# A change to a kernel

A Trainium2 kernel in raw Bass. Each change is traced through the code before it is run; then its result is given, and at the end why.

## The inputs

From the reference program:

~~~python
D_MODEL = 1024
BATCH = 1
SEQ = 256
DEPTH = 1
M_HEADS = 4
M_V_WIDTH = 2 * D_MODEL
M_QK_WIDTH = D_MODEL
M_DV = M_V_WIDTH // M_HEADS
M_DK = M_QK_WIDTH // M_HEADS
M_CHUNK = 128
CONV_K = 4
A_HEADS = D_MODEL // 128
A_DH = 64
A_QK_WIDTH = A_HEADS * 2 * A_DH
A_V_WIDTH = A_HEADS * 2 * A_DH
Q_BLOCK = 128
REL_BUCKETS = 32
REL_MAX_DIST = 128
EPS = 1e-6
SPLITS = (M_QK_WIDTH, M_QK_WIDTH, M_V_WIDTH, M_V_WIDTH, M_V_WIDTH, M_HEADS, M_HEADS,
          A_QK_WIDTH, A_QK_WIDTH, A_V_WIDTH, A_V_WIDTH, D_MODEL, D_MODEL)
N_IN = 3 * M_QK_WIDTH - M_QK_WIDTH + 3 * M_V_WIDTH + 2 * M_HEADS + 2 * A_QK_WIDTH + 2 * A_V_WIDTH + 2 * D_MODEL
GRID_W = 64
CTX_LEN = 256
CONV_WIDTH = D_MODEL // 2
RET_HEADS = 4
RET_HEAD_DIM = (D_MODEL - CONV_WIDTH) // RET_HEADS
RET_WIDTH = RET_HEADS * RET_HEAD_DIM
MIX_WIDTH = CONV_WIDTH + RET_WIDTH
RET_CHUNK = 128
ROPE_BASE = 10000.0
N_EXPERTS = 16
EC_CAPACITY_FACTOR = 2
D_EXPERT = 2 * D_MODEL
RMS_EPS = 1e-6
GN_EPS = 1e-6
def setup_inputs(seed=0):
    out = dict(first_inputs(seed))
    for name, value in second_inputs(seed + 1).items():
        if name != "x":
            out[name + "_2"] = value
    return out
def setup_inputs(seed=0):
    import zlib
    import numpy as np
    out = dict(_drawn_inputs(seed))
    spreads = {}
    factors = {'conv_b': 8.0,
     'lam_q1': 8.0,
     'lam_q2': 8.0,
     'anorm_g': 3.077,
     'post_ffn_g_2': 4.016,
     'conv_b_2': 3.101,
     'ret_norm_g_2': 2.87,
     'b_router_2': 8.0}
    for name, (base, spread) in spreads.items():
        noise = np.random.default_rng([zlib.crc32(name.encode()), seed]).standard_normal(out[name].shape)
        drawn = base * np.exp(spread * noise) if base else spread * noise
        out[name] = __import__('jax').numpy.asarray(drawn.astype(out[name].dtype))
    for name, factor in factors.items():
        out[name] = (out[name] * factor).astype(out[name].dtype)
    return out
~~~

## The kernel

This version passes the check below. Parts that the changes do not touch are left out, as marked.

~~~python
from contextlib import ExitStack
import math
import numpy as np
import concourse.bass as bass
from concourse import mybir
F32 = mybir.dt.float32
F32R = mybir.dt.float32r
ALU = mybir.AluOpType
ACT = mybir.ActivationFunctionType
AX = mybir.AxisListType.X
P = 128
T = 256
NT = T // P
D = 1024
KD = D // P
W = 512
MH, MDV, MDK = 4, 512, 256
AH, ADH = 8, 64
RH, RD = 4, 128
NBUCKET, MAXDIST = 32, 128
NE, CAP, DE = 16, 32, 2048
# ... lines 22 to 29 left out
ROWS, COLS, CONST, EARLY, LATE = {}, {}, {}, {}, {}
# ... lines 31 to 36 left out
_lay(ROWS, ("final_g", D), ("ret_norm_g", W), ("b_router", NE), ("decay", 2 * RH), ("lam", 4 * ADH))
# ... lines 38 to 40 left out
_lay(CONST, ("ident", P), ("iota", P), ("causal", P))
# ... lines 42 to 44 left out
def constants():
    one = np.zeros((P, CONST["all"][1]), np.float32)
    def put(a, table, name, v):
        s, n = table[name]
        a[:v.shape[0], s:s + n] = v.reshape(v.shape[0], n)
    p, j = np.arange(P)[:, None], np.arange(P)[None, :]
    put(one, CONST, "ident", (p == j).astype(np.float32))
# ... lines 52 to 83 left out
SLOTS = (
# ... lines 85 to 143 left out
    after = {}
# ... lines 145 to 179 left out
        misc[5].append(f"HF{2 * h + 1}")
        if h == 3:
            break
    for q in range(4):
        misc[4 + q % 2].append(f"AF{q}")
    for q in range(4):
        misc[4 + q % 2].append(f"CF{q}")
    for q in range(4):
        misc[4 + q % 2].append(f"YF{q}")
    for q in range(4):
        misc[4 + q].append(f"XF{q}")
    misc[6].append("BR2")
    for q in range(2):
        misc[4 + q].append(f"QF{q}")
    for q in range(2):
        misc[4 + q].append(f"KF{q}")
    for q in range(2):
        misc[6 + q].append(f"ST{q}")
    for h in range(RH):
        misc[4 + h % 2].append(f"RS{h}")
    for q in range(2):
        misc[6 + q].append(f"RV{q}")
    for q in range(2):
        misc[4 + q].append(f"RF{q}")
    for t in range(NT):
        misc[6] += [f"H2F{t}0"]
        misc[7] += [f"H2F{t}1"]
        misc[4 + t] += [f"LG{t}"]
    for b in misc:
        uses[b] += misc[b]
    return uses
BANK_USES = _bank_uses()
USE = {name: (b, i) for b, names in BANK_USES.items() for i, name in enumerate(names)}
NCH = 12
E_FIRST = 12
E_PAIRS = 5
LAST_AT = (6, 2)
E_ORDER = (16, 0, 66, 82, "HT", 34, "ring2", "ring0", "WS0", "WS2", 50, 16)
E_PAIR_AT = (66, "ring0", "WS0", 34, 0)
E_PAIR_FREE = (4, 8, 10, 11, 12)
class Order:
    def __init__(self, e, own):
        self.e, self.own, self.n, self.counts, self.behind = e, own, 0, {}, None
    def mark(self, to):
        if to is None:
            self.n += 1
            return self.own, self.n
        if isinstance(to, tuple):
            return to
        self.counts[to.name] = self.counts.get(to.name, 0) + 1
        return to, self.counts[to.name]
def build(nc, dram, out):
    ctx = ExitStack()
    with ctx:
        sems = {}
        def S(name):
            if name not in sems:
                sems[name] = ctx.enter_context(nc.semaphore(name))
            return sems[name]
        FULL = [S(f"full{b}") for b in range(8)]
        FREE = [S(f"free{b}") for b in range(8)]
        def full(name):
            return FULL[USE[name][0]], USE[name][1] + 1
        def free(name):
            return FREE[USE[name][0]], USE[name][1] + 1
        MEM_AT = 16512
        RING_AT, WS_AT, HT_AT, X_AT, ARENA_AT, KEEP_AT = 0, 32, 64, 80, 88, 200
        named = [0]
        def buf(kb, *shape, dtype=F32):
            named[0] += 1
            n = int(np.prod(shape))
            v = nc.alloc_sbuf_tensor_at(f"b{named[0]}", [P, n], dtype, offset=MEM_AT + int(kb * 1024))[:, :]
            if len(shape) == 2:
                return v.rearrange("p (a b) -> p a b", a=shape[0])
            if len(shape) == 3:
                return v.rearrange("p (a b c) -> p a b c", a=shape[0], b=shape[1])
            return v
        def at(kb, *shape, dtype=F32):
            return buf(ARENA_AT + kb, *shape, dtype=dtype)
        kept = [0]
        def small(*shape, dtype=F32):
            n = int(np.prod(shape))
            v = buf(KEEP_AT + kept[0] / KB, *shape, dtype=dtype)
# ... lines 263 to 265 left out
        ps = ctx.enter_context(nc.psum_tensor("ps", [P, 8, W], F32))
# ... lines 267 to 273 left out
        wr, wr2 = small(KD, NE), small(KD, NE)
        SC2C, SH2C, SC8, SH8, brt1, brt2 = small(KD), small(KD), small(8), small(8), small(NE), small(NE)
        brt, table, lg, lgs, lt1, lt2 = small(NE), small(AH), small(2 * RH), small(2 * RH), small(2 * RH), small(2 * RH)
# ... lines 277 to 285 left out
        msq, hsq, mrs, osq = small(NT, 2), small(NT), small(NT), small(NT, 2)
        aff, rmax = small(NT, NE), small(NT)
# ... lines 288 to 295 left out
        ident, iota, causal = (part(const, CONST, n) for n in ("ident", "iota", "causal"))
# ... lines 297 to 304 left out
        QT, KT = at(0, KD, T), at(8, KD, T)
# ... lines 306 to 341 left out
        H2T = [at(98 + 4 * i, KD, P) for i in range(2)]
        ACC, FG2, GG2, FJ = buf(HT_AT, NT, D), buf(HT_AT, NT, D), buf(HT_AT + 8, D), [buf(HT_AT + 12 + 2 * i, W) for i in range(2)]
        HD, HTT, YS = at(98, W), at(100, 4, P), at(102, W)
        AFFR, Z, XS, XT, GT = at(106, NT, P), at(107, NT, P), at(108, T), at(109, 2, P), at(110, T)
        junk = [at(106 + i, T) for i in range(4)]
        E_AT = {"HT": HT_AT, "ring0": RING_AT, "ring2": RING_AT + 16, "WS0": WS_AT, "WS2": WS_AT + 16}
        EW = [buf(E_AT[w] if w in E_AT else ARENA_AT + w, 4096) for w in E_ORDER]
        EP = [buf(E_AT[w] if w in E_AT else ARENA_AT + w, 8192) for w in E_PAIR_AT]
        OPERAND = {"H": (HTH, HTL), "HM": (HMH, HML), "HA": (HAH, HAL), "Y": (YTH, YTL), "C": (CTH, CTL),
                   "H2": (HTH, HTL), "MIX": (MXH, MXL)}
        def operand_ready(kind, kp):
            if kind == "MIX":
                return free(f"RF{kp - 2}") if kp >= 2 else (S("v_mixc"), kp + 1)
            if kind in ("H", "C", "H2"):
                return S("v_mod"), {"H": 1, "C": 5, "H2": 9}[kind] + kp
            return free({"HM": "HF", "HA": "AF", "Y": "YF"}[kind] + str(kp))
        def half_done(g):
            s, kp, first, last, step = HALVES[g]
            return full(SLOTS[s][0] + "b") if last else (S("p_half"), HALF_COUNT[g])
        def ring_free(i):
            what, n = LOADS[i]
            if what == "w":
                return S("v_lo"), 2 * n + 2
            if n >= NADA_PE:
                return S("v_ada"), n - NADA_PE + 1
            return full("R1") if n == NADA_PE - 1 else (S("p_ada"), n + 1)
        def landed(what):
            i = LOAD_AT[what]
            return S(f"ring{i % RING}"), 16 * (i // RING + 1)
        def ada_chunk(a):
            if a < 8:
                return "w_ada_2", 0, 4, 1, a
            if a < 16:
                return "w_ada_2", 2 * D, 4, 1, a - 8
            if a < 20:
                return "w_ada", 2 * D, 2, 2, a - 16
            return "w_ada_2", 4 * D, 4, 1, a - 20
        def expert_weight(n):
            if n < E_FIRST:
                return EW[n], (S(f"ew{n}"), 16)
            m, g = (n - E_FIRST) // 2, n % 2
            return EP[m % E_PAIRS][:, g * 4096:(g + 1) * 4096], (S(f"ew{m % E_PAIRS}"), 16 * (m // E_PAIRS + 2))
        def pair_src(n):
            e_, c = n // NCH, n % NCH // 2
            if c < 4:
                w_ = dram["w_gate"] if c < 2 else dram["w_up"]
                return w_[e_, 512 * (c % 2):512 * (c % 2) + 512, :].rearrange("(p b) n -> p (b n)", b=4)
            return dram["w_down"][e_, 1024 * (c - 4):1024 * (c - 4) + 1024, :].rearrange("(p b) n -> p (b n)", b=8)
        def chunk_src(n):
            return pair_src(n)[:, n % 2 * 4096:(n % 2 + 1) * 4096]
        block = ctx.enter_context(nc.Block())
        @block.sync
        def _(e):
            e.dma_start(X, dram["x"].rearrange("(t p) d -> p t d", p=P)).then_inc(S("x_in"), 16)
            def ada0(i, k):
                for s in range(2):
                    c0 = s * D + i * W
                    src = dram["w_ada"][k * P:(k + 2) * P, c0:c0 + W].rearrange("(k p) n -> p k n", p=P)
                    e.dma_start(ADA0[:, i, k:k + 2, s * W:(s + 1) * W], src).then_inc(S(f"ada0_{i}_{k}"), 16)
            def ring_load(i):
                what, n = LOADS[i]
                if i >= RING:
                    e.wait_ge(*ring_free(i - RING))
                if what == "w":
                    s, kp = HALVES[2 * n][0:2]
                    _, _, w, c0, _ = SLOTS[s]
                    src = dram[w][kp * 2 * P:(kp * 2 + 4) * P, c0:c0 + W].rearrange("(k p) n -> p k n", p=P)
                    if i == 0:
                        e.dma_start(ring[0][:, 0:2], src[:, 0:2]).then_inc(S("w_first"), 16)
                        e.dma_start(ring[0][:, 2:4], src[:, 2:4]).then_inc(S("ring0"), 16)
                        return
                    e.dma_start(ring[i % RING], src).then_inc(S(f"ring{i % RING}"), 16)
                else:
                    w, c0, groups, kt, q = ada_chunk(n)
                    src = dram[w][q * kt * P:(q + 1) * kt * P, c0:c0 + groups * W].rearrange("(k p) n -> p k n", p=P)
# ... lines 417 to 452 left out
            pairs = (NE * NCH - E_FIRST) // 2
# ... lines 454 to 460 left out
            for q in range(4):
                bs = slice(2 * (q % 2), 2 * (q % 2) + 2)
                e.dma_start(last_to[:, bs, q // 2, :], last_from[:, bs, q // 2, :]).then_inc(S(f"ew{E_PAIRS + q}"), 16)
            e.wait_ge(S("v_out"), 1)
            e.dma_start(out[0:P, :], FG2[:, 0, :]).then_inc(S("out"), 16)
            for n in range(2):
                e.wait_ge(S("v_out"), n + 2)
                ns = slice(n * W, (n + 1) * W)
                e.dma_start(out[P:T, ns], FG2[:, 1, ns]).then_inc(S("out"), 16)
            e.wait_ge(S("out"), 3 * 16)
        @block.tensor
        def _(e):
# ... lines 473 to 480 left out
            def mm(o, lhsT, rhs, start, stop):
                return e.matmul(o, lhsT, rhs, start=start, stop=stop, skip_group_check=True)
            def flip(o, i):
                k = i.shape[0]
                return e.transpose(o, i, ident[0:k, 0:k])
# ... lines 486 to 491 left out
            def half(g, ts):
                s, kp, first, last, step = HALVES[g]
                name, kind, w, c0, of = SLOTS[s]
# ... lines 495 to 519 left out
                if kind == "N":
                    for t in ts:
                        bank, tok = pair_of(s)[t], slice(t * P, (t + 1) * P)
# ... lines 523 to 529 left out
                else:
                    for kk in range(2):
                        k = 2 * kp + kk
                        for j in range(4):
                            bank, js = pair_of(s)[j // 2], slice(j * P, (j + 1) * P)
# ... lines 535 to 542 left out
            def ada(a):
                w, c0, groups, kt, q = ada_chunk(a)
# ... lines 545 to 606 left out
            def attn_scores(h):
# ... lines 608 to 612 left out
                for m in range(2):
                    r = slice(ADH * m, ADH * (m + 1))
                    mm(ps[:, 4 + m, 0:T], QAT[r, h, P:T], KAT[r, h, :], True, True)
                for m in range(2):
                    r = slice(ADH * m, ADH * (m + 1))
# ... lines 618 to 634 left out
            def states(d):
# ... lines 636 to 638 left out
                for h in range(RH):
                    hs = slice(h * RD, (h + 1) * RD)
# ... lines 641 to 651 left out
            def ret_values(h):
# ... lines 653 to 660 left out
                hs = slice(h * RD, (h + 1) * RD)
# ... lines 662 to 669 left out
            def keep_clock(n, b=1):
                for _ in range(n):
                    mm(ps[:, b, P:T], ident, ident, True, True)
# ... lines 673 to 699 left out
            for g, ts in UNITS:
# ... lines 701 to 765 left out
                if (s, c) == (36, 0):
                    begin("BR2")
                    e.wait_ge(S("v_wr2"), 1)
                    for k in range(KD):
                        ins = mm(ps[0:1, 6, 0:NE], SH2C[:, k:k + 1], wr[:, k, :], k == 0, k == KD - 1)
# ... lines 771 to 797 left out
                    ret_values(2)
                if (s, c) == (41, 1):
                    ret_values(3)
                if (s, c) == (43, 2):
                    e.wait_ge(S("v_ry"), 1)
                    flip_pair("RF0", RY, 0)
                    flip_pair("RF1", RY, 2)
                for a in ADA_AT.get((s, c), ()):
                    if a < NADA_PE:
                        ada(a)
                if (s, c) in ADA_SUM:
                    ada_sum(ADA_SUM[s, c])
            def h2_flips(t):
                for g in range(2):
                    b = begin(f"H2F{t}{g}")
                    e.wait_ge(S("v_x2"), 2 * t + g + 1)
                    for k in range(4):
                        ins = flip(ps[:, b, k * P:(k + 1) * P], X[:, t, (4 * g + k) * P:(4 * g + k + 1) * P])
                    ins.then_inc(FULL[b], 1)
            def router(t, g):
                b = USE[f"LG{t}"][0]
                e.wait_ge(*free(f"H2F{t}{g}"))
                for k in range(4 * g, 4 * g + 4):
                    ins = mm(ps[:, b, 0:NE], H2T[t][:, k, :], wr2[:, k, :], k == 0, k == KD - 1)
                if g == 1:
                    ins.then_inc(FULL[b], 1)
            e.wait_ge(S("v_wr2"), 1)
            h2_flips(0)
            begin("LG0")
            keep_clock(2, 4)
            router(0, 0)
            router(0, 1)
            h2_flips(1)
            begin("LG1")
            keep_clock(2, 5)
# ... lines 833 to 849 stand in the diff
                    e.wait_ge(S("v_gt"), x)
                for t in range(NT):
                    ins = flip(ps[:, 1, T + t * P:T + (t + 1) * P], AFFR[:, t, :])
                ins.then_inc(S("p_row"), 1)
                if x == 0:
                    keep_clock(10, 7)
                e.wait_ge(S("v_one"), x + 1)
                if x:
                    e.wait_ge(S("v_xt"), 2 * x)
                for t in range(NT):
                    for j in range(4):
                        ins = mm(ps[32 * j:32 * j + 32, 0, 0:T].rearrange("p (q l) -> p q l", l=2), ONE[:, t, :],
                                 XC[:, t, j // 2, j % 2], t == 0, t == NT - 1)
                ins.then_inc(S("p_gath"), 1)
                e.wait_ge(S("v_sel2"), x + 1)
                for t in range(NT):
                    ins = flip(ps[:, 1, t * P:(t + 1) * P], Z[:, t, :])
                ins.then_inc(S("p_zt"), 1)
                e.wait_ge(S("a_xs"), x + 1)
                for b in range(2):
                    ins = flip(ps[:, 0, T + b * P:T + (b + 1) * P], XS[:, b::2])
                ins.then_inc(S("p_xt"), 1)
                e.wait_ge(S("v_xt"), 2 * x + 2)
                for c in range(8):
                    j = c % 4
                    if x and c == 0:
                        e.wait_ge(S("a_sg"), x)
                    if x and c == 4:
                        e.wait_ge(S("v_hd"), x)
                    n = x * NCH + c
                    w, landed_ = expert_weight(n)
                    e.wait_ge(*landed_)
                    for b in range(2):
                        for n_ in range(4):
                            ins = mm(ps[32 * n_:32 * n_ + 32, 2 + c // 4, :].rearrange("p (q l) -> p q l", l=4),
                                     XT[:, b, 32 * j:32 * j + 32], hidden(w, b, n_), j == 0 and b == 0, j == 3 and b == 1)
                    ins.then_inc(S("p_use"), 1)
                    if x == NE - 1 and c in (1, 2):
                        e.wait_ge(S("v_acc1"), NE - 1)
                        carry(0, c - 1)
                e.wait_ge(S("v_hd"), x + 1)
                if x:
                    e.wait_ge(S("a_ht"), x)
                for b in range(4):
                    ins = flip(ps[:, 4, b * P:(b + 1) * P], HD[:, b::4])
                ins.then_inc(S("p_ht"), 1)
                e.wait_ge(S("a_ht"), x + 1)
                if x:
                    e.wait_ge(S("a_y"), x)
                for c in range(8, NCH):
                    j = c - 8
                    n = x * NCH + c
                    w, landed_ = expert_weight(n)
                    if n < NE * NCH - 1:
                        e.wait_ge(*landed_)
                    if n == NE * NCH - 1:
# ... lines 906 to 912 stand in the diff
                e.wait_ge(S("v_gt"), x + 1)
                if x == NE - 1:
                    break
                e.wait_ge(S("a_y"), x + 1)
                for t in range(NT):
                    if t == 1:
                        e.wait_ge(S("v_acc0"), x + 1)
                    if t == 0 and x:
                        e.wait_ge(S("v_acc1"), x)
                    for nd in range(2):
                        r = slice(64 * nd, 64 * nd + 64)
                        ins = mm(ps[:, 6 + nd, :], GT[r, t * P:(t + 1) * P], YS[r, :], True, True)
                    ins.then_inc(S(f"p_sc{t}"), 1)
# ... lines 926 to 938 stand in the diff
            last_part(2)
            last_part(3)
            last_sum(1)
        @block.scalar
        def _(e):
            order = Order(e, S("a_own"))
            def act(o, i, f, scale=1.0, bias=0.0, accum=None, to=None):
                if order.behind:
                    e.wait_ge(*order.behind)
                mark = order.mark(to)
                if accum is None:
                    e.activation(o, i, f, bias=bias, scale=scale).then_inc(mark[0], 1)
                else:
                    e.activation(o, i, f, bias=bias, scale=scale, accum_out=accum).then_inc(mark[0], 1)
                order.behind = mark
            def copy(o, i, to=None, scale=1.0):
                act(o, i, ACT.Copy, scale=scale, to=to)
            def hi(g):
                if g >= NHALF:
                    return
                e.wait_ge(*((S("w_first"), 16) if g == 0 else landed(("w", g // 2))))
                if g >= NWS:
                    e.wait_ge(*half_done(g - NWS))
                slot = ring[LOAD_AT["w", g // 2] % RING]
                copy(WHI[g % NWS], slot[:, 2 * (g % 2):2 * (g % 2) + 2, :], to=S("a_hi"))
            def modulate_hi(name, dst, gs, sh):
                q, b = int(name[2]), USE[name][0]
                if q % 2 == 0:
                    e.wait_ge(*full(name))
                    for i in range(2):
                        k = 2 * q + i
                        act(HS[0][:, i * T:(i + 1) * T], ps[:, b, i * T:(i + 1) * T], ACT.Identity, scale=gs[:, k:k + 1],
                            bias=sh[:, k:k + 1], to=free(name) if i else None)
                else:
                    e.wait_ge(*free(name))
                copy(dst[:, 2 * q:2 * q + 2, :].rearrange("p a b -> p (a b)"), HS[q % 2], to=S("a_mod"))
            def turned_hi(name, dst, k):
                b = USE[name][0]
                e.wait_ge(*full(name))
                copy(dst[:, k:k + 2, :].rearrange("p a b -> p (a b)"), ps[:, b, :], to=S("a_turn"))
            def scaled_hi(name, dst, k, g):
                b = USE[name][0]
                e.wait_ge(*full(name))
                for i in range(2):
                    copy(dst[:, k + i, :], ps[:, b, i * T:(i + 1) * T], scale=g[:, k + i:k + i + 1], to=S("a_turn"))
# ... lines 984 to 988 left out
            def columns(name, o, scale=1.0):
                for i in range(2):
                    n = name + "ab"[i]
                    e.wait_ge(*full(n))
                    copy(o[:, 2 * i:2 * i + 2, :].rearrange("p a b -> p (a b)"), ps[:, USE[n][0], :], to=free(n), scale=scale)
            def conv(name, dst, c0, i):
                n = name + "ab"[i]
                e.wait_ge(*full(n))
                for j in range(2):
                    c = c0 + 2 * i + j
                    act(dst[:, c % KD, :], ps[:, USE[n][0], j * T:(j + 1) * T], ACT.Identity, scale=cw[:, 3, c:c + 1],
                        bias=cb[:, c:c + 1], to=S("a_conv"))
            def conv_silu(name, dst, c0):
                for i in range(2):
                    e.wait_ge(*free(name + "ab"[i]))
                two = dst[:, c0 % KD:c0 % KD + 4, :].rearrange("p a b -> p (a b)")
# ... lines 1005 to 1017 left out
            act(cst, cols[:, 0:3 * KD], ACT.Exp, scale=-1.0, to=S("a_cst"))
            e.wait_ge(S("x_in"), 16)
            for t in range(NT):
                act(XJ[:, t, :], X[:, t, :], ACT.Square, accum=csq[:, t:t + 1], to=S("a_xsq"))
            for q in range(4):
                e.wait_ge(*full(f"XT{q}"))
                copy(XTS[:, q, :], ps[:, 2 + q, :], to=free(f"XT{q}"))
            def tokens_hi(q):
                for i in range(2):
                    k = 2 * q + i
                    act(HTH[:, k, :], XTS[:, q, i * T:(i + 1) * T], ACT.Identity, scale=GS[:, k:k + 1], bias=SH[:, k:k + 1],
# ... lines 1029 to 1035 left out
            for g in range(NHALF):
# ... lines 1037 to 1042 left out
                if (s, c) == (2, 1):
                    e.wait_ge(S("v_ls1"), 1)
                    act(lt1, lt1, ACT.Exp, scale=-1.0, to=S("a_ls1"))
# ... lines 1046 to 1048 left out
                    copy(WIF[0], wif, to=S("a_wif"))
                if s in (2, 4, 6, 8):
                    name, dst, c0 = {2: ("Q0", QT, 0), 4: ("K0", KT, 8), 6: ("Q1", QT, 4), 8: ("K1", KT, 12)}[s]
                    if s > 2 and c < 2:
                        conv(name, dst, c0, c)
                    if s == 2 and c > 1:
                        conv(name, dst, c0, c - 2)
# ... lines 1056 to 1060 left out
                if (s, c) == (3, 2):
                    e.wait_ge(S("v_gabs"), 1)
                    act(gt1, gt1, ACT.Exp, scale=-1.0, to=S("a_gabs"))
                if (s, c) == (6, 0):
                    e.wait_ge(S("v_gm"), 1)
                    act(gf, gf, ACT.Exp, scale=-1.0, to=S("a_gf"))
# ... lines 1067 to 1071 left out
                if s in (9, 11) and c == 0:
                    columns(f"QA{(s - 9) // 2}", QAT[:, 2 * (s - 9):2 * (s - 9) + 4, :], scale=ADH ** -0.5)
# ... lines 1074 to 1080 left out
                if 14 <= s < 22 and c == 1:
                    h = s - 14
                    e.wait_ge(*full(f"AV{h}"))
                    copy(HA[:, :, h * P:(h + 1) * P], ps[:, 6, 0:T].rearrange("p (t e) -> p t e", t=NT))
                    act(AJ[:, 0:P], ps[:, 6, 0:P], ACT.Square, accum=assq[:, h:h + 1])
                    act(AJ[:, P:T], ps[:, 6, P:T], ACT.Square, accum=assq[:, AH + h:AH + h + 1], to=free(f"AV{h}"))
                if 13 <= s < 21 and c == 3:
                    h = s - 13
                    e.wait_ge(*full(f"FL{h}"))
                    copy(AT[h % 2], ps[:, USE[f"FL{h}"][0], 0:3 * P], to=free(f"FL{h}"))
                if 12 <= s < 20 and c == 3:
# ... lines 1092 to 1094 left out
                    for m in range(2):
                        act(L[:, m, 0:T], L[:, m, 0:T], ACT.Exp, bias=mx[:, m, 0:1], accum=sm[:, m, 0:1])
                        act(L[:, m, T:T + P], L[:, m, T:T + P], ACT.Exp, bias=mx[:, m, 1:2], accum=sm[:, m, 1:2],
# ... lines 1098 to 1100 left out
                if 19 <= s < 23 and c == 1:
                    n = s - 19
                    for t in range(NT):
                        u = 2 * n + t
                        e.wait_ge(S("v_og"), u + 1)
                        act(TA[u % 3], HM[:, t, n * W:(n + 1) * W], ACT.Square, accum=hssq[:, u:u + 1], to=S("a_hssq"))
# ... lines 1107 to 1121 left out
                if (s, c) == (24, 3):
                    e.wait_ge(S("cx_in"), 16)
                    for t in range(NT):
                        act(CJ, CXN[:, t, :], ACT.Square, accum=csq[:, t:t + 1], to=S("a_xsq"))
# ... lines 1126 to 1134 left out
                if (s, c) == (34, 0):
                    for t in range(NT):
                        e.wait_ge(S("v_x"), t + 1)
                        act(XJ2[:, t, :], X[:, t, :], ACT.Square, accum=xsq[:, 0, t:t + 1], to=S("a_x"))
                if (s, c) == (34, 1):
                    for t in range(NT):
                        e.wait_ge(S("v_x"), NT + t + 1)
                        act(XJ2[:, t, :], X[:, t, :], ACT.Square, accum=xsq[:, 1, t:t + 1], to=S("a_x"))
# ... lines 1143 to 1163 left out
                if (s, c) in ((37, 2), (37, 3), (38, 2), (38, 3)):
                    h = ((37, 2), (37, 3), (38, 2), (38, 3)).index((s, c))
                    act(XI[:, 0, h, :], part(late, LATE, "n1"), ACT.Exp, scale=lgs[:, h:h + 1])
                    act(XI[:, 1, h, :], part(late, LATE, "n2"), ACT.Exp, scale=lgs[:, RH + h:RH + h + 1], to=S("a_xi"))
# ... lines 1168 to 1171 left out
                if (s, c) == (38, 3):
                    for q in range(2):
                        e.wait_ge(*full(f"QF{q}"))
                        copy(QXT[:, 2 * q:2 * q + 2, :].rearrange("p a b -> p (a b)"), ps[:, 4 + q, :], to=free(f"QF{q}"))
                if (s, c) == (39, 0):
                    rows("V2b", lambda t: VX[:, t, :])
                if (s, c) == (39, 2):
                    for q in range(2):
                        e.wait_ge(*full(f"KF{q}"))
                        copy(KXT[:, 2 * q:2 * q + 2, :].rearrange("p a b -> p (a b)"), ps[:, 4 + q, :], to=free(f"KF{q}"),
                             scale=RD ** -0.5)
                if (s, c) in ((39, 3), (40, 0)):
# ... lines 1184 to 1186 left out
                    copy(SF[:, d, :], ps[:, 6 + d, :], to=free(f"ST{d}"))
                if (s, c) == (40, 0):
                    columns("CC", CVC)
                if (s, c) == (41, 1):
                    e.wait_ge(*free("CXb"))
                    for i in range(4):
                        act(CVM[:, i, :], CVU[:, i, :], ACT.Identity, scale=w2[:, 1, i:i + 1], bias=b2[:, i:i + 1], to=S("a_cv"))
                if (s, c) == (41, 2):
                    for t in range(NT):
                        e.wait_ge(*full(f"RV{t}"))
                        copy(RY[:, t, :], ps[:, 6 + t, :], to=free(f"RV{t}"))
# ... lines 1198 to 1202 left out
                if (s, c) == (42, 1):
                    for q in range(2):
                        e.wait_ge(*free("CB" + "ab"[q]))
                        copy(MXH[:, 2 * q:2 * q + 2, :], CVM[:, 2 * q:2 * q + 2, :], to=S("a_mixc"))
            def first_square(t, n):
                name = f"WP{n}" + "ab"[t]
                e.wait_ge(*full(name))
                act(MJ, ps[:, USE[name][0], :], ACT.Square, accum=msq[:, t, n:n + 1], to=S("a_msq"))
            def second_square(t):
                e.wait_ge(S("v_x2"), 2 * t + 2)
                e.wait_ge(*free("WP1b"))
                act(SJ, X[:, t, :], ACT.Square, accum=hsq[:, t:t + 1], to=S("a_hsq"))
            def h2_turned(t):
                for g in range(2):
                    n = f"H2F{t}{g}"
                    e.wait_ge(*full(n))
                    copy(H2T[t][:, 4 * g:4 * g + 4, :], ps[:, USE[n][0], :].rearrange("p (k n) -> p k n", k=4), to=free(n))
            def softmax_exp(t):
                e.wait_ge(S("v_lmax"), t + 1)
                act(aff[:, t, :], aff[:, t, :], ACT.Exp, accum=rmax[:, t:t + 1], to=S("a_aff"))
            act(warm[:, 0:1], warm[:, 0:1], ACT.Exp)
            first_square(0, 0)
            first_square(0, 1)
            first_square(1, 0)
            first_square(1, 1)
            h2_turned(0)
            second_square(0)
            h2_turned(1)
            softmax_exp(0)
            softmax_exp(1)
            act(warm[:, 0:1], warm[:, 0:1], ACT.Silu)
            for x in range(NE):
                e.wait_ge(S("p_gath"), x + 1)
                copy(XS, ps[:, 0, 0:T], to=S("a_xs"))
                e.wait_ge(S("p_use"), x * NCH + 4)
                if x:
                    e.wait_ge(S("v_hd"), x)
                act(HD, ps[:, 2, :], ACT.Silu, to=S("a_sg"))
                e.wait_ge(S("p_ht"), x + 1)
                copy(HTT.rearrange("p a b -> p (a b)"), ps[:, 4, :], to=S("a_ht"))
                if x:
                    e.wait_ge(S("p_sc1"), x)
                if x < NE - 1:
                    e.wait_ge(S("p_use"), (x + 1) * NCH)
# ... lines 1247 to 1259 stand in the diff
            def tt(o, a, b, op, to=None):
                if order.behind:
                    e.wait_ge(*order.behind)
                mark = order.mark(to)
                e.tensor_tensor(o, a, b, op).then_inc(mark[0], 1)
                order.behind = mark
            def ts(o, a, s1, s2, op0, op1=None, to=None):
                if order.behind:
                    e.wait_ge(*order.behind)
                mark = order.mark(to)
                if op1 is None:
                    e.tensor_scalar(o, a, s1, None, op0).then_inc(mark[0], 1)
                else:
                    e.tensor_scalar(o, a, s1, s2, op0, op1).then_inc(mark[0], 1)
                order.behind = mark
            def stt(o, a, s, b, op0, op1, to=None):
                if order.behind:
                    e.wait_ge(*order.behind)
                mark = order.mark(to)
                e.scalar_tensor_tensor(out=o, in0=a, scalar=s, in1=b, op0=op0, op1=op1).then_inc(mark[0], 1)
                order.behind = mark
            def recip(o, a, to=None):
                if order.behind:
                    e.wait_ge(*order.behind)
                mark = order.mark(to)
                e.reciprocal(o, a).then_inc(mark[0], 1)
                order.behind = mark
            def copy(o, a, to=None):
                if order.behind:
                    e.wait_ge(*order.behind)
                mark = order.mark(to)
                e.tensor_copy(o, a).then_inc(mark[0], 1)
                order.behind = mark
            def reduce(o, a, op, to=None):
# ... lines 1294 to 1372 left out
            copy(crep, cst[:, 0:KD].unsqueeze(2).broadcast_to([P, KD, 32]))
            copy(crep2[:, :, 0:16], cst[:, KD:2 * KD].unsqueeze(2).broadcast_to([P, KD, 16]))
            copy(crep2[:, :, 16:32], cst[:, 2 * KD:3 * KD].unsqueeze(2).broadcast_to([P, KD, 16]), to=S("v_crep"))
# ... lines 1376 to 1380 left out
            def modulation(i):
                e.wait_ge(*full(f"R0{i}"))
                copy(MOD0[i], ps[:, 7, 0:T], to=free(f"R0{i}"))
# ... lines 1384 to 1403 left out
            def conv(name, dst, c0, i):
                for j in ((0, 1), (2,), (3,))[i]:
                    n = name + "ab"[j // 2]
                    c = c0 + j
# ... lines 1408 to 1424 left out
            def ada(a):
                w, c0, groups, kt, q = ada_chunk(a)
# ... lines 1427 to 1484 left out
            for g in range(NHALF):
# ... lines 1486 to 1517 left out
                if (s, c) == (3, 1):
# ... lines 1519 to 1521 left out
                    copy(gf, ps[32:32 + MH, 6, 0:T], to=free("GATE"))
# ... lines 1523 to 1540 left out
                if (s, c) == (7, 1):
                    e.wait_ge(*full("GF"))
                    copy(ccol, ps[:, 6, 0:8].rearrange("p (t h) -> p t h", t=NT))
                    copy(emcol, ps[:, 6, 8:16].rearrange("p (t h) -> p t h", t=NT), to=free("GF"))
                if (s, c) in ((7, 2), (7, 3)):
# ... lines 1546 to 1548 left out
                    for j in range(2):
# ... lines 1550 to 1552 left out
                        copy(ET[:, h, P:2 * P], nm[:, P:2 * P])
# ... lines 1554 to 1560 left out
                if (s, c) == (9, 0):
                    e.wait_ge(*full("R1"))
                    copy(MODT[0], ps[:, 7, :], to=free("R1"))
# ... lines 1564 to 1661 left out
                if (s, c) == (33, 1):
                    v3, v4 = (ps[:, 6 + i, :].rearrange("p (b n j) -> p n b j", b=4, n=4) for i in range(2))
                    e.wait_ge(*full("R3F"))
                    copy(SH2C.rearrange("p (n b) -> p n b", n=2), v3[:, 2:4, :, 0], to=free("R3F"))
                    e.wait_ge(*full("R4F"))
                    copy(SC2C.rearrange("p (n b) -> p n b", n=2), v4[:, 0:2, :, 0], to=free("R4F"))
                    e.wait_ge(S("router_in"), 32)
                    tt(wr2, wr, SC2C.unsqueeze(2).broadcast_to([P, KD, NE]), ALU.mult, to=S("v_wr2"))
                if (s, c) == (36, 2):
                    e.wait_ge(*full("BR2"))
                    tt(brt1[0:1, :], ps[0:1, 6, 0:NE], brt[0:1, :], ALU.add, to=free("BR2"))
# ... lines 1673 to 1798 left out
            def gained(t, n):
                name = f"WP{n}" + "ab"[t]
                e.wait_ge(S("a_msq"), 2 * t + n + 1)
                ns = slice(n * W, (n + 1) * W)
                tt(M[t][:, ns], ps[:, USE[name][0], :], G1[:, ns], ALU.mult, to=free(name))
            def residual(t):
# ... lines 1805 to 1811 left out
                for n in range(2):
                    ns = slice(n * W, (n + 1) * W)
                    stt(X[:, t, ns], M[t][:, ns], v, X[:, t, ns], ALU.mult, ALU.add, to=S("v_x2"))
# ... lines 1815 to 1825 left out
            def logits(t):
# ... lines 1827 to 1830 left out
                stt(a_, ps[:, 4 + t, 0:NE], hsq[:, t:t + 1], brt2, ALU.mult, ALU.add, to=free(f"LG{t}"))
# ... lines 1832 to 1848 left out
            for x in range(NE):
                if x:
                    e.wait_ge(S("p_row"), x)
                    copy(AFFR, aff[:, :, x:x + 1].broadcast_to([P, NT, P]), to=S("v_sel"))
# ... lines 1853 to 1866 left out
                e.tensor_tensor(rank, over, same, ALU.add).then_inc(S("v_r2"), 1)
                e.wait_ge(S("v_r2"), x + 1)
                for t in range(NT):
                    ins = e.tensor_scalar(ONE[:, t, :], iota[:, 0:CAP], rank[:, t:t + 1], hsq[:, t:t + 1], ALU.is_equal, ALU.mult)
                ins.then_inc(S("v_one"), 1)
                for t in range(NT):
                    ins = e.tensor_scalar(Z[:, t, :], iota, rank[:, t:t + 1], aff[:, t, x:x + 1], ALU.is_equal, ALU.mult)
                ins.then_inc(S("v_sel2"), 1)
                e.wait_ge(S("p_xt"), x + 1)
                four = [v.rearrange("p (j l) -> p l j", l=2).unsqueeze(3).broadcast_to([P, 2, 4, CAP]) for v in (SC8, SH8)]
                xt = XT.rearrange("p b (j n) -> p b j n", j=4)
                e.tensor_tensor(xt, ps[:, 0, T:2 * T].rearrange("p (b j n) -> p b j n", b=2, j=4), four[0], ALU.mult).then_inc(S("v_xt"), 1)
                e.wait_ge(S("v_xt"), 2 * x + 1)
                e.tensor_tensor(xt, xt, four[1], ALU.add).then_inc(S("v_xt"), 1)
                e.wait_ge(S("p_zt"), x + 1)
                if x:
                    e.wait_ge(S("p_sc1"), x)
                e.tensor_copy(GT, ps[:, 1, 0:T]).then_inc(S("v_gt"), 1)
                e.wait_ge(S("a_sg"), x + 1)
                e.wait_ge(S("p_use"), x * NCH + 8)
                if x:
                    e.wait_ge(S("p_ht"), x)
                e.tensor_tensor(HD, HD, ps[:, 3, :], ALU.mult).then_inc(S("v_hd"), 1)
                if x == NE - 1:
                    break
                for t in range(NT):
                    e.wait_ge(S(f"p_sc{t}"), x + 1)
                    a_ = ACC[:, t, :].rearrange("p (n w) -> p n w", n=2)
                    if x == 0:
                        e.tensor_copy(a_, ps[:, 6:8, :]).then_inc(S(f"v_acc{t}"), 1)
                    else:
                        e.wait_ge(S(f"v_acc{t}"), x)
                        e.tensor_tensor(a_, a_, ps[:, 6:8, :], ALU.add).then_inc(S(f"v_acc{t}"), 1)
            order.behind = (S("v_acc1"), NE - 1)
# ... lines 1901 to 1912 stand in the diff
                    final_mean(0)
                final_gain(0, n)
            final_mean(1)
            for t in range(NT):
                e.wait_ge(S("g_pow"), 14 + t)
                for ns in (slice(0, D),) if t == 0 else (slice(0, W), slice(W, D)):
                    stt(FG2[:, t, ns], FG2[:, t, ns], osq[:, t, 0:1], X[:, t, ns], ALU.mult, ALU.add, to=S("v_out"))
        @block.gpsimd
        def _(e):
            def load(o, i, name):
                e.dma_start(o, i).then_inc(S(name), 16)
            def power(n, v):
                e.wait_ge(S("v_pow"), n)
                if n > 1:
                    e.wait_ge(S("g_pow"), n - 1)
                else:
                    e.wait_ge(S("g_set"), 3)
                e.tensor_tensor(v, v, gate_pow[:, 0:v.shape[1]], ALU.pow).then_inc(S("g_pow"), 1)
            e.memset(gate_pow, -0.5).then_inc(S("g_set"), 1)
            e.memset(ones, 1.0).then_inc(S("g_set"), 1)
            e.memset(warm, 0.0).then_inc(S("g_set"), 1)
            e.memset(wif, 0.0).then_inc(S("g_wif"), 1)
            power(1, csq)
            e.wait_ge(S("v_lo"), 7)
            load(lg, row("decay").partition_broadcast(P), "few_in")
            load(lam4, row("lam").partition_broadcast(P), "few_in")
            e.wait_ge(S("g_wif"), 1)
            for j in range(2):
                load(wif[:, :, 32 * j:32 * j + MH], dram["w_in"][:, IM + j * MH:IM + (j + 1) * MH].rearrange("(k p) n -> p k n", p=P), "few_in")
            load(early[0:NBUCKET, :], dram["early"][0:NBUCKET, :], "bias_in")
            load(table[0:NBUCKET, :], dram["rel_bias"], "bias_in")
            load(wr, dram["w_router"].rearrange("(k p) n -> p k n", p=P), "router_in")
            load(brt, row("b_router").partition_broadcast(P), "router_in")
            toep, one = dram["toeplitz"], dram["distances"]
# ... lines 1947 to 1988 left out
            load(dram["mods"][5 * D:5 * D + NE].unsqueeze(0), brt1[0:1, :], "brt_out")
            e.wait_ge(S("brt_out"), 16)
            load(brt2, dram["mods"][5 * D:5 * D + NE].partition_broadcast(P), "brt_in")
# ... lines 1992 to 1998 left out
            load(GG2, dram["mods"][4 * D:5 * D].partition_broadcast(P), "gg_in")
            for t in range(NT):
                power(14 + t, osq[:, t, 0:1])
# ... lines 2002 to 2039 left out
def program(nc, arrays):
    dram = {n: nc.dram_tensor(f"in_{n}", v.shape, F32, kind="ExternalInput").ap() for n, v in arrays.items()}
    dram["distances"] = nc.dram_tensor("distances", (AH, 2 * T), F32, kind="Internal").ap()
    dram["toeplitz"] = nc.dram_tensor("toeplitz", (AH, 32, 2 * T), F32, kind="Internal").ap()
    dram["mods"] = nc.dram_tensor("mods", (5 * D + NE,), F32, kind="Internal").ap()
# ... lines 2045 to 2054 left out
~~~

## The check

Each version is built for the chip and then run in the instruction-level simulator with its race detector on. The run must end, and the outputs must be finite and agree with the reference within bounds. A version can fail by a data race, a semaphore race, a deadlock, NaN or inf, wrong values, a read of memory that it has not written, or a refusal by the build. The simulator fills memory that was never written with NaN and refuses most reads of bytes that still belong to an earlier tile.

## Change 1, to the kernel above

~~~diff
--- before.py
+++ after.py
@@ -833,17 +833,22 @@
             router(1, 0)
             router(1, 1)
             keep_clock(8, 7)
-            def carry(t, nd):
-                mm(ps[:, LAST_AT[t] + nd, :], ident, ACC[:, t, nd * W:(nd + 1) * W], True, False)
+            def carry(t, q):
+                quarters = ACC[:, t, :].rearrange("p (n q w) -> p q n w", n=2, q=2)
+                mm(ps[:, LAST_AT[t] + q, :].rearrange("p (n w) -> p n w", n=2), ident, quarters[:, q], True, False)
             for b in range(8):
                 e.wait_ge(FREE[b], len(BANK_USES[b]))
             XC = X.rearrange("p t (c q g l) -> p t c g q l", c=2, g=2, l=2)
             def hidden(w, b, n):
                 return w.rearrange("p (b c q g l) -> p b c g q l", b=2, c=2, g=2, l=4)[:, b, n // 2, n % 2]
-            def down(x, w, j, b, nd):
-                g = 2 * nd + b % 2
-                return mm(ps[32 * g:32 * g + 32, 0 if x == NE - 1 and nd else 5, :], HTT[:, b, 32 * j:32 * j + 32],
-                          w[:, b * D + nd * W:b * D + (nd + 1) * W], j == 0 and b < 2, j == 3 and b >= 2)
+            def down(w, j, b, o, c0):
+                n = o.shape[-1]
+                return mm(o, HTT[:, b, 32 * j:32 * j + 32], w[:, b * D + c0:b * D + c0 + n], j == 0 and b < 2, j == 3 and b >= 2)
+            def down_last(w, j, b, nd):
+                for q in range(2):
+                    g = 2 * q + b % 2
+                    ins = down(w, j, b, ps[32 * g:32 * g + 32, 5 - 5 * nd, 0:T], nd * W + q * T)
+                return ins
             for x in range(NE):
                 e.wait_ge(S("v_sel"), x + 1)
                 if x:
@@ -906,7 +911,11 @@
                         break
                     for b in range(4):
                         for nd in range(2):
-                            ins = down(x, w, j, b, nd)
+                            g = 2 * nd + b % 2
+                            if x == NE - 1:
+                                ins = down_last(w, j, b, nd)
+                            else:
+                                ins = down(w, j, b, ps[32 * g:32 * g + 32, 5, :], nd * W)
                     ins.then_inc(S("p_use"), 1)
                     if x == NE - 1 and c < 10:
                         carry(1, c - 8)
@@ -926,13 +935,15 @@
             def last_part(q):
                 e.wait_ge(S(f"ew{E_PAIRS + q}"), 32)
                 for b in (2 * (q % 2), 2 * (q % 2) + 1):
-                    ins = down(NE - 1, w, 3, b, q // 2)
+                    ins = down_last(w, 3, b, q // 2)
                 ins.then_inc(S("p_use"), 1)
             def last_sum(nd):
                 e.wait_ge(S("a_y"), NE + nd)
-                r = slice(64 * nd, 64 * nd + 64)
                 for t in range(NT):
-                    mm(ps[:, LAST_AT[t] + nd, :], GT[r, t * P:(t + 1) * P], YS[r, :], False, True).then_inc(S("p_sum"), 1)
+                    for q in range(2):
+                        r = slice(64 * q, 64 * q + 64)
+                        mm(ps[:, LAST_AT[t] + q, nd * T:(nd + 1) * T], GT[r, t * P:(t + 1) * P], YS[r, nd * T:(nd + 1) * T],
+                           False, True).then_inc(S("p_sum"), 1)
             last_part(0)
             last_part(1)
             last_sum(0)
@@ -1247,13 +1258,12 @@
                     copy(YS, ps[:, 5, :], to=S("a_y"))
             for n in range(2):
                 e.wait_ge(S("p_use"), NE * NCH + 1 + 2 * n)
-                r = slice(64 * n, 64 * n + 64)
-                copy(YS[r, :], ps[r, 5 - 5 * n, :], to=S("a_y"))
+                copy(YS[:, n * T:(n + 1) * T], ps[:, 5 - 5 * n, 0:T], to=S("a_y"))
                 for t in range(NT):
-                    e.wait_ge(S("p_sum"), 2 * n + t + 1)
+                    e.wait_ge(S("p_sum"), 4 * n + 2 * t + 2)
                     if t:
                         e.wait_ge(S("v_fg"), 2 * n + 1)
-                    act(FJ[t], ps[:, LAST_AT[t] + n, :], ACT.Square, scale=D ** -0.5, accum=osq[:, t, n:n + 1], to=S("a_osq"))
+                    act(FJ[t].rearrange("p (q w) -> p q w", q=2), ps[:, LAST_AT[t]:LAST_AT[t] + 2, n * T:(n + 1) * T], ACT.Square, scale=D ** -0.5, accum=osq[:, t, n:n + 1], to=S("a_osq"))
         @block.vector
         def _(e):
             order = Order(e, S("v_own"))
@@ -1901,12 +1911,13 @@
             e.wait_ge(S("gg_in"), 16)
             def final_gain(t, n):
                 ns = slice(n * W, (n + 1) * W)
-                tt(FG2[:, t, ns], ps[:, LAST_AT[t] + n, :], GG2[:, ns], ALU.mult, to=S("v_fg"))
+                o, g = (v.rearrange("p (q w) -> p q w", q=2) for v in (FG2[:, t, ns], GG2[:, ns]))
+                tt(o, ps[:, LAST_AT[t]:LAST_AT[t] + 2, n * T:(n + 1) * T], g, ALU.mult, to=S("v_fg"))
             def final_mean(t):
                 e.wait_ge(S("a_osq"), NT + t + 1)
                 ts(osq[:, t, 0:1], osq[:, t, 0:1], osq[:, t, 1:2], EPS, ALU.add, ALU.add, to=S("v_pow"))
             for n in range(2):
-                e.wait_ge(S("p_sum"), NT * n + 2)
+                e.wait_ge(S("p_sum"), 4 * n + 4)
                 final_gain(1, n)
                 e.wait_ge(S("a_osq"), NT * n + 1)
                 if n:
~~~

### Trace

1. The hunks, in order.
   - PE helpers: `carry(t, q)` writes bank `LAST_AT[t]+q` from a strided view of ACC. `down` takes its output and column. `down_last` writes 256 columns of bank 5 (nd=0) or 0 (nd=1) in all four quadrants.
   - Down loop: the last expert calls `down_last`; others call `down` with bank 5 in full.
   - Tail PE: `last_part` uses `down_last`. `last_sum(nd)` makes four matmuls into banks 6, 7, 2, 3, columns `nd*T:(nd+1)*T`, with four `p_sum` increments.
   - ScalarE: YS is copied by column halves. The `p_sum` waits are rescaled, and Square reads two banks.
   - VectorE: `final_gain` reads two banks, and its wait becomes `4 * n + 4`.

2. Does the column mapping close? `down_last` puts column nd\*512+q\*256+w at partitions 64q..64q+63, bank 5-5nd, column w. The copy moves it to YS[64q.., nd\*256+w]. `last_sum` reads `YS[r, nd * T:(nd + 1) * T]` and writes bank LAST_AT[t]+q, column nd\*256+w. `carry` splits D as (n q w) with w=256, so bank q column n\*256+w holds ACC column n\*512+q\*256+w. `final_gain` views ns of FG2 and GG2 as (q w), which is nd\*512+q\*256+w. All agree.

3. Are the non-last experts changed? `down(w, j, b, ps[32g.., 5, :], nd * W)` has n=512 and slice b\*D+nd\*W of width 512. This equals the old operands, with the same start and stop flags. Closed.

4. Accumulation flags in `down_last`. For nd=0, b=0 opens quadrants 0 and 2, b=1 opens 1 and 3, and b=2,3 add. The Trainium skill (PSUM) says `first_mm` clears bits of the bank in the quadrants written; each quadrant holds one group here. Bank 0 is the same for nd=1. Then `carry` with start=True covers all 512 columns and 128 partitions of its bank, so both later `last_sum` halves find set bits and add. All carries (c=1,2,8,9) precede `last_sum`. Closed.

5. Bank 0 is now written in quadrants 0 and 1 too. Its earlier readers in the expert loop are the XS copy and the `v_xt` multiply. PE has waited `S("a_xs"), x + 1` and `S("v_xt"), 2 * x + 2` before the hidden matmuls. Bank 5 is guarded by `e.wait_ge(S("a_y"), x)`, 15 for x=15. Banks 2 and 3 are free for `carry(1, ...)` by `S("v_hd"), x + 1`, and VectorE waited `a_sg` before producing that. Closed.

6. Counts. `p_use` is 191 at the break, 192 and 193 after parts 0 and 1, 194 and 195 after parts 2 and 3. ScalarE waits 193 and 195. `a_y` is 15 after the loop, then 16 and 17; `last_sum` waits 16 and 17. `p_sum` runs 1..4 in nd=0 and 5..8 in nd=1. ScalarE waits 2, 4, 6, 8; VectorE waits 4 and 8. No cycle: `v_fg` 1 needs `p_sum` 4 only, and `a_osq` 1 needs `p_sum` 2 only. Closed.

7. YS hazards. The copy for n=0 follows `p_sc1` 15, so the previous scatter has read YS. The copy for n=1 writes columns 256:512 while `last_sum(0)` read 0:256, already counted by `p_sum` 4. Both halves of YS are written before their reads. GT's two 64-partition halves serve as the two copies in the ordinary scatter, as before. Closed.

8. Operand shapes. Matmul output [128,2,256] lies inside one bank. Vector and scalar reads of `ps[:, 6:8, ...]` with shape [128,2,256] match their outputs; VectorE has one PSUM input. FG2 shares bytes with ACC, but every carry is ahead of `p_sum` 4 on PE, where matmuls complete in order. FJ is 512 wide, starts at HT_AT+12 and is split in two. Closed.

9. Do the two halves now share banks while someone still reads? Before, nd=0 used banks 6 and 2, and nd=1 used 7 and 3. Now `last_sum(1)` writes columns 256:512 of banks 6, 7, 2, 3, each of which is read at columns 0:256 for n=0. PE's wait is only `e.wait_ge(S("a_y"), NE + nd)`, that is 17.
   - ScalarE's n=0 Squares: `act` waits `order.behind`, so the copy giving `a_y` 17 follows both. Ordered.
   - VectorE `final_gain(1, 0)`, banks 2 and 3, `v_fg` 1: ScalarE's t=1 Square waits `S("v_fg"), 2 * n + 1` = 1 and precedes `a_y` 17. Ordered.
   - VectorE `final_gain(0, 0)`, banks 6 and 7, `v_fg` 2: it starts after `a_osq` 1. Is there a wait on `v_fg` 2 before PE's write? ScalarE's t=1 Square needs `v_fg` 1 only, the n=1 copy needs `a_osq` 2 and `p_use` 195, and `last_part(2)` and `last_part(3)` wait DMA semaphores. None depends on `v_fg` 2. ScalarE's first `v_fg` wait above 2 is 3, in n=1 t=1, after PE has already written.

10. So the VectorE read of banks 6 and 7 (columns 0:256, all quadrants) and the PE write of banks 6 and 7 (columns 256:512) are unordered. The bytes differ, but the Trainium skill (PSUM) says two engines in one bank × quadrant collide even at disjoint columns. The same hole lets ScalarE's n=1 t=0 Square (waiting `p_sum` 6) read banks 6 and 7 against `final_gain(0, 0)`, where reads against reads collide too.

11. Does timing hide it? The VectorE op takes about (120+512)/0.96 = 660 ns. On ScalarE a Square of about 570 ns and then a 256-column copy come first, so overlap in time is unlikely, but that is no ordering. The kernel elsewhere guards such bank-only pairs: `S("v_gt"), x` before the AFFR flips into columns T:2T of bank 1 while VectorE reads 0:T. That suggests the pair matters if the detector judges by order rather than by clock.

12. Weighing: values, counts and flags close. The one fault is the missing edge from `final_gain(0, 0)` to `last_sum(1)` on banks 6 and 7, absent on every schedule. The forecast is a data race in the form of a PSUM bank conflict, with doubt only about a detector that needs real overlap.

Verdict before the run: it fails with a data race (chance of passing: 30 in 100).

### Result

The version failed with a data race.

~~~text
PsumBankConflict: PSUM bank conflict (core 0): PE WRITE(ps) and the earlier DVE READ(ps) both use PSUM bank 6, partitions 0-31, and nothing orders them: the earlier instruction is DVE instruction #928 and engine PE is only synchronized with DVE instructions through #927.
Prior Instruction I-11341 : DVE TensorTensor wait:S[v_fg]>=1 out=[dt.float32@b174_222_set:[[2048, 128], [1, 512]]] in=[dt.float32@ps_set+3072:[[4096, 128], [512, 2], [1, 256]], dt.float32@b175_223_set:[[1024, 128], [1, 512]]] op=AluOpType.mult  update:S[v_fg]++1
Current Instruction I-7217 :  PE Matmult wait:S[a_y]>=17 out=[dt.float32@ps_set+3328:[[4096, 128], [1, 256]]] in=[dt.float32@b180_228_set+256:[[512, 64], [1, 256]], dt.float32@b185_233_set:[[256, 64], [1, 128]]] start_tensor_calc=False stop_tensor_calc=True tile_size=(64, 128) tile_position=(0, 0)  update:S[p_sum]++1
~~~

## Trying a fix

Steps 9 and 10 found it. I-11341, DVE #928, is `final_gain(0, 0)` at `ps_set+3072`; I-7217, at `ps_set+3328`, is the first matmul of `last_sum(1)`. Its `a_y` 17 reaches only #927. The repair tried here is to supply `v_fg` 2 to PE.

~~~diff
--- before.py
+++ after.py
@@ -940,4 +940,6 @@
             def last_sum(nd):
                 e.wait_ge(S("a_y"), NE + nd)
+                if nd:
+                    e.wait_ge(S("v_fg"), 2)
                 for t in range(NT):
                     for q in range(2):
~~~

`v_fg` 2 is the completion of `final_gain(0, 0)`, so the writes to banks 6 and 7 follow its read. The later Square behind `p_sum` 6 inherits that order. No cycle arises: `v_fg` 2 needs only `p_sum` 4 and `a_osq` 1, both from the first half, and `v_fg` 3 needs `p_sum` 8. The remaining risk is a fault hidden behind this one, such as in the two-bank Square; the counts argue against it. Chance of passing: 92 in 100.

The patched version passed the check.

The run confirms that the wait for `v_fg` 2 clears the conflict without a deadlock; the patched version was not run on a chip. The patch cures the fault and keeps the whole change, giving up the overlap of `last_sum(1)` with `final_gain(0, 0)`. "needs only `p_sum` 4 and `a_osq` 1" is false: `v_fg` 2 also needs `v_fg` 1 and `gg_in` 16, neither of which waits for `last_sum(1)`'s matmuls. For `gg_in` this rests on the patched run having ended, because lines just before its load are left out.

## Why change 1 failed

The rule comes from the message and the Trainium skill (PSUM): accesses by two engines to one bank × quadrant collide even at disjoint columns. Before the change nd=1 had banks of its own, 7 and 3, while nd=0 used 6 and 2, so the second half needed no wait for the first half's readers.

On a chip, harm needs real overlap. After `v_fg` 1 the page formulas give roughly 660 ns for the VectorE read against about 930 ns of Square and copy before `a_y` 17, so overlap is unlikely but not excluded (not run).

The trace in hindsight. The forecast was right, for the real cause. Step 9 decided it, by finding that no wait before PE's write depends on `v_fg` 2; step 10 added the bank × quadrant rule. The message settles step 11's doubt: the detector judges by order, not by real overlap.

Step 6 says that `v_fg` 1 needs `p_sum` 4 only. VectorE has also waited `S("gg_in"), 16` by then; the conclusion that there is no cycle holds.

Step 10's second pair, ScalarE's n=1 t=0 Square against `final_gain(0, 0)`, is not named by the message. In the patched version the two still share banks 6 and 7, but they are ordered: the Square waits `p_sum` 6, which PE raises only after its wait for `v_fg` 2.

To carry over. When a change packs two phases into different columns of the same PSUM banks, check, for each bank × quadrant that both phases use, that every access of the later phase is ordered after every access of the earlier phase by another engine, reads included. A reader whose semaphore value nobody waits for is the one easily missed.
